# A change to a kernel

A Trainium2 kernel in Tile. Each change is traced through the code before it is run; then its result is given, and at the end why.

## The reference

~~~python
import jax, jax.numpy as jnp
from jax import lax
import numpy as np
D_MODEL = 2048
BATCH = 1
SEQ = 256
DEPTH = 1
MIX_WIDTH = D_MODEL
FOURIER_WIDTH = D_MODEL // 4
FOURIER_GROUPS = 4
FOURIER_GROUP_DIM = FOURIER_WIDTH // FOURIER_GROUPS
RWKV_WIDTH = MIX_WIDTH - FOURIER_WIDTH
RWKV_HEAD_DIM = 64
RWKV_HEADS = RWKV_WIDTH // RWKV_HEAD_DIM
DECAY_LORA = 64
ICLR_LORA = 64
GATE_LORA = 224
D_FF = -(-8 * D_MODEL // (3 * 256)) * 256
ALPHA = (2.0 * DEPTH) ** 0.25
BETA = (8.0 * DEPTH) ** -0.25
LN_EPS = 1e-5
GN_EPS = 64e-5
F_OFF = 0
R_OFF = F_OFF + FOURIER_WIDTH
K_OFF = R_OFF + RWKV_WIDTH
V_OFF = K_OFF + RWKV_WIDTH
G_OFF = V_OFF + RWKV_WIDTH
WF_OFF = G_OFF + GATE_LORA
WB_OFF = WF_OFF + DECAY_LORA
AF_OFF = WB_OFF + DECAY_LORA
AB_OFF = AF_OFF + ICLR_LORA
IN_COLS = AB_OFF + ICLR_LORA
SHIFT_COLS = IN_COLS - R_OFF
kernel_name = "fnet_rwkv7_hybrid_deepnorm_block"
def _layernorm(x, g, b):
    xf = x.astype(jnp.float32)
    mu = jnp.mean(xf, -1, keepdims=True)
    var = jnp.mean(jnp.square(xf - mu), -1, keepdims=True)
    return ((xf - mu) * lax.rsqrt(var + LN_EPS)).astype(x.dtype) * g + b
def _centred_shift(p):
    z = jnp.zeros_like(p[:, :1])
    prev = jnp.concatenate([z, p[:, :-1]], axis=1)
    nxt = jnp.concatenate([p[:, 1:], z], axis=1)
    return 0.5 * (prev + nxt)
def _fourier_mixer(u):
    B, S, _ = u.shape
    ug = u.reshape(B, S, FOURIER_GROUPS, FOURIER_GROUP_DIM).astype(jnp.float32)
    f = jnp.fft.fft2(ug, axes=(1, 3), norm="ortho").real
    return f.reshape(B, S, FOURIER_WIDTH).astype(u.dtype)
def _wkv_scan(r, w, k, v, a, b):
    Bn, H2, N = r.shape[1:]
    def step(state, inp):
        r_t, w_t, k_t, v_t, a_t, b_t = inp
        sa = jnp.einsum('bhij,bhj->bhi', state, a_t)
        state = (state * w_t[:, :, None, :] + sa[..., None] * b_t[:, :, None, :]
                 + v_t[..., None] * k_t[:, :, None, :])
        y_t = jnp.einsum('bhij,bhj->bhi', state, r_t)
        return state, y_t
    s0 = jnp.zeros((Bn, H2, N, N), jnp.float32)
    _, y = lax.scan(step, s0, (r, w, k, v, a, b))
    return y
def _rwkv7_bidir(p, mu_shift, w_up_f, w_up_b, w0_f, w0_b, a_up_f, a_up_b, a0_f, a0_b,
                 g_up, k_k, k_a, r_k, lnx_g, lnx_b):
    B, S, _ = p.shape
    H, N = RWKV_HEADS, RWKV_HEAD_DIM
    p = p + (_centred_shift(p) - p) * mu_shift
    o = lambda off, n: p[..., off - R_OFF: off - R_OFF + n]
    r, k, v = o(R_OFF, RWKV_WIDTH), o(K_OFF, RWKV_WIDTH), o(V_OFF, RWKV_WIDTH)
    g = jax.nn.sigmoid(o(G_OFF, GATE_LORA)) @ g_up
    def decay(wd, up, w0):
        wl = -jax.nn.softplus(-(w0 + jnp.tanh(wd) @ up)) - 0.5
        return jnp.exp(-jnp.exp(wl.astype(jnp.float32)))
    w_f = decay(o(WF_OFF, DECAY_LORA), w_up_f, w0_f)
    w_b = decay(o(WB_OFF, DECAY_LORA), w_up_b, w0_b)
    a_f = jax.nn.sigmoid(a0_f + o(AF_OFF, ICLR_LORA) @ a_up_f)
    a_b = jax.nn.sigmoid(a0_b + o(AB_OFF, ICLR_LORA) @ a_up_b)
    heads = lambda t: t.reshape(B, S, H, N)
    kk = heads(k * k_k).astype(jnp.float32)
    kk = kk / jnp.maximum(jnp.linalg.norm(kk, axis=-1, keepdims=True), 1e-12)
    k_f = k * (1.0 + (a_f - 1.0) * k_a)
    k_b = k * (1.0 + (a_b - 1.0) * k_a)
    flip = lambda t: jnp.flip(t, axis=1)
    f32 = lambda t: heads(t).astype(jnp.float32)
    def both(tf, tb):
        return jnp.swapaxes(jnp.concatenate([tf, flip(tb)], axis=2), 0, 1)
    y = _wkv_scan(both(f32(r), f32(r)), both(f32(w_f), f32(w_b)), both(f32(k_f), f32(k_b)),
                  both(f32(v), f32(v)), both(-kk, -kk),
                  both(kk * f32(a_f), kk * f32(a_b)))
    y = jnp.swapaxes(y, 0, 1)
    y = y[:, :, :H] + flip(y[:, :, H:])
    mu = jnp.mean(y, -1, keepdims=True)
    var = jnp.mean(jnp.square(y - mu), -1, keepdims=True)
    y = ((y - mu) * lax.rsqrt(var + GN_EPS)).reshape(B, S, RWKV_WIDTH).astype(p.dtype)
    y = y * lnx_g + lnx_b
    bonus = jnp.sum(heads(r) * heads(k_f + k_b) * r_k, -1, keepdims=True) * heads(v)
    return (y + bonus.reshape(B, S, RWKV_WIDTH)) * g
def setup_inputs(seed: int = 0) -> dict:
    key = jax.random.key(seed)
    ks = iter(jax.random.split(key, 32))
    L, D, RW = DEPTH, D_MODEL, RWKV_WIDTH
    nrm = lambda shape, scale: jax.random.normal(next(ks), shape, jnp.float32) * scale
    uni = lambda shape, lo, hi: jax.random.uniform(next(ks), shape, jnp.float32, lo, hi)
    x = nrm((BATCH, SEQ, D), 1.0)
    w_in = nrm((L, D, IN_COLS), D ** -0.5)
    w_in = w_in.at[:, :, V_OFF:V_OFF + RW].multiply(BETA)
    return {
        "x": x,
        "w_in": w_in,
        "mu_shift": uni((L, SHIFT_COLS), 0.0, 1.0),
        "w_up_f": nrm((L, DECAY_LORA, RW), 0.1 * DECAY_LORA ** -0.5),
        "w_up_b": nrm((L, DECAY_LORA, RW), 0.1 * DECAY_LORA ** -0.5),
        "w0_f": uni((L, RW), -5.0, 0.0),
        "w0_b": uni((L, RW), -5.0, 0.0),
        "a_up_f": nrm((L, ICLR_LORA, RW), ICLR_LORA ** -0.5),
        "a_up_b": nrm((L, ICLR_LORA, RW), ICLR_LORA ** -0.5),
        "a0_f": nrm((L, RW), 0.1),
        "a0_b": nrm((L, RW), 0.1),
        "g_up": nrm((L, GATE_LORA, RW), GATE_LORA ** -0.5),
        "k_k": 0.85 + nrm((L, RW), 0.02),
        "k_a": 1.0 + nrm((L, RW), 0.02),
        "r_k": nrm((L, RWKV_HEADS, RWKV_HEAD_DIM), 0.1),
        "lnx_g": 1.0 + nrm((L, RW), 0.02),
        "lnx_b": nrm((L, RW), 0.02),
        "w_out": nrm((L, MIX_WIDTH, D), BETA * MIX_WIDTH ** -0.5),
        "ln1_g": 1.0 + nrm((L, D), 0.02),
        "ln1_b": nrm((L, D), 0.02),
        "w_ffn_gate": nrm((L, D, D_FF), BETA * D ** -0.5),
        "w_ffn_up": nrm((L, D, D_FF), BETA * D ** -0.5),
        "w_ffn_down": nrm((L, D_FF, D), BETA * D_FF ** -0.5),
        "ln2_g": 1.0 + nrm((L, D), 0.02),
        "ln2_b": nrm((L, D), 0.02),
    }
def reference(x, w_in, mu_shift, w_up_f, w_up_b, w0_f, w0_b, a_up_f, a_up_b, a0_f, a0_b,
              g_up, k_k, k_a, r_k, lnx_g, lnx_b, w_out, ln1_g, ln1_b,
              w_ffn_gate, w_ffn_up, w_ffn_down, ln2_g, ln2_b):
    for l in range(DEPTH):
        proj = jnp.einsum('bsd,dc->bsc', x, w_in[l])
        y_fourier = _fourier_mixer(proj[..., F_OFF:R_OFF])
        y_rwkv = _rwkv7_bidir(proj[..., R_OFF:], mu_shift[l], w_up_f[l], w_up_b[l],
                              w0_f[l], w0_b[l], a_up_f[l], a_up_b[l], a0_f[l], a0_b[l],
                              g_up[l], k_k[l], k_a[l], r_k[l], lnx_g[l], lnx_b[l])
        mix = jnp.einsum('bsc,cd->bsd', jnp.concatenate([y_fourier, y_rwkv], -1), w_out[l])
        h = _layernorm(ALPHA * x + mix, ln1_g[l], ln1_b[l])
        ff = jax.nn.silu(h @ w_ffn_gate[l]) * (h @ w_ffn_up[l])
        x = _layernorm(ALPHA * h + ff @ w_ffn_down[l], ln2_g[l], ln2_b[l])
    return x
_drawn_inputs = setup_inputs
def setup_inputs(seed=0):
    import zlib
    import numpy as np
    out = dict(_drawn_inputs(seed))
    spreads = {}
    factors = {'w_up_f': 8.0,
     'w_up_b': 8.0,
     'a0_f': 8.0,
     'a0_b': 8.0,
     'k_k': 40.883,
     'k_a': 8.0,
     'lnx_g': 23.048,
     'lnx_b': 24.503,
     'ln1_g': 7.65,
     'ln1_b': 7.864,
     'ln2_g': 8.277,
     'ln2_b': 8.183}
    for name, (base, spread) in spreads.items():
        noise = np.random.default_rng([zlib.crc32(name.encode()), seed]).standard_normal(out[name].shape)
        drawn = base * np.exp(spread * noise) if base else spread * noise
        out[name] = __import__('jax').numpy.asarray(drawn.astype(out[name].dtype))
    for name, factor in factors.items():
        out[name] = (out[name] * factor).astype(out[name].dtype)
    return out
~~~

## The kernel

This version passes the check below. Parts that the changes do not touch are left out, as marked.

~~~python
import heapq
import math
from contextlib import ExitStack, contextmanager
import numpy as np
import concourse.bass as bass
import concourse.tile as tile
from concourse import mybir
F32 = mybir.dt.float32
F32R = mybir.dt.float32r
AF = mybir.ActivationFunctionType
OP = mybir.AluOpType
PSUM = bass.MemoryType.PSUM
D = 2048
S = 256
KD = D // 128
FW = 512
RW = 1536
NPAIR = RW // 128
DFF = 5632
FT = DFF // 128
ALPHA = 2.0 ** 0.25
LN_EPS = 1e-5
GN_EPS = 64e-5
C1 = -0.5 * math.exp(-0.5)
T_W, T_A, T_G0, T_G1 = 0, 1, 2, 3
T_F = 4
T_R = 8
T_K = 20
T_V = 32
NT = 44
V_MU = 0
# ... lines 32 to 35 left out
V_KK = V_A0B + 12
V_KA = V_KK + 12
V_RK = V_KA + 12
V_LG = V_RK + 12
V_LB = V_LG + 12
NV = V_LB + 12
def view(t, off, dims, parts=None):
    base = t if parts is None else t[parts[0]:parts[1]]
    return bass.AP(tensor=base.tensor, offset=base.offset + off, ap=[list(base.ap[0])] + [list(d) for d in dims])
class Queue:
    def __init__(self, prog, name, engine):
        self.prog, self.name, self.engine = prog, name, engine
    def __getattr__(self, method):
        return lambda *a, **k: self.prog.add(self, method, a, k)
class Program:
    def __init__(self, nc):
        self.nc = nc
        self.ops, self.tiles, self.bias, self.fusing = [], {}, 0, None
        self.act, self.dve, self.pool = Queue(self, "act", nc.scalar), Queue(self, "dve", nc.vector), Queue(self, "pool", nc.gpsimd)
        self.pe, self.sp = Queue(self, "pe", nc.tensor), Queue(self, "sp", nc.sync)
    @contextmanager
    def ahead(self, n):
        self.bias, old = n, self.bias
        yield
        self.bias = old
    @contextmanager
    def fused(self):
        self.fusing = len(self.ops)
        yield
        self.fusing = None
    @contextmanager
    def together(self):
        n = len(self.ops)
        yield
        group = [k for k in range(n, len(self.ops)) if self.ops[k]["q"] is self.pe]
        preds = sorted({p for k in group for p in self.ops[k]["preds"] if p < n})
        for k in group:
            self.ops[k]["preds"] = preds + [p for p in self.ops[k]["preds"] if p >= n]
    @staticmethod
    def region(ap):
        dims, t = [list(d) for d in ap.ap], ap.tensor
        if bass.MemoryType.PSUM in str(t._space):
# ... lines 78 to 101 left out
    @staticmethod
    def count(ap):
        n = 1
        for _, k in list(ap.ap)[1:]:
            n *= k
        return n
    def cost(self, eng, method, outs, ins, k, args):
        n = max(self.count(x) for x in outs + ins)
        psum = any(bass.MemoryType.PSUM in str(x.tensor._space) for x in outs + ins if hasattr(x.tensor, "_space"))
        ptrs = sum(1 for x in ins if self.count(x) == 1) if n > 1 else 0
        if eng == "pe":
            n, m = self.count(outs[0]), self.count(ins[0])
            if ins[0].dtype == F32R:
                return max(107, n / 2.4 + 3)
            if method == "transpose":
                return 109 if m == 128 and ins[0].ap[0][1] == 128 else 56
            return max(m, n) * 4 / 2.4 * (1.0 if max(m, n) > 64 else 0.76) + 3 if m != 32 else 30
        if eng == "act":
            return 54 + 0.833 * n + 93 * ptrs + (40 if not psum else 0)
        if eng == "pool":
            return (40 if method == "memset" else 147) + (0.9 if method == "memset" else 2.15) * n + 150 * ptrs
        if eng == "sp":
            return max(500, 4 * self.count(outs[0]) * list(outs[0].ap)[0][1] / 360)
        if method == "reciprocal":
            return 65 + 6.5 * n
        half = method in ("tensor_copy", "tensor_scalar") and not psum
        return 69 + (0.52 if half else 1.04) * n + 60 * ptrs
    @staticmethod
    def mode(out, a):
        return a.ap[0][1], 128 if a.ap[0][1] == 128 and out.ap[0][1] > 64 else out.ap[0][1]
    def add(self, queue, method, args, kw):
        aps = [x for x in list(args) + list(kw.values()) if hasattr(x, "tensor") and hasattr(x, "ap")]
        outs = [kw["out"]] if "out" in kw else aps[:1]
        ins = [x for x in aps if x is not outs[0]]
# ... lines 136 to 169 left out
    LAT = ((143, 131, 159, 270, 124), (128, 127, 155, 256, 120), (75, 74, 102, 250, 67), (197, 200, 200, 0, 190),
           (1900, 1900, 1900, 2000, 1900))
    TICK = 10240 / 3
    TILING, TABLE = 11000.0, 3000.0
    def clock(self, t, c, rows):
        left, now = c, t
        while left > 1e-9:
            k = int(now // self.TICK)
            rate = 1.0 if self.columns.get(k - 1, 0) >= 3060 else 0.5
            d = min(left / rate, (k + 1) * self.TICK - now + 1e-6)
            self.columns[k] = self.columns.get(k, 0) + d * rate * 2.4 * rows
            left -= d * rate
            now += d
        return now - t
# ... lines 184 to 260 left out
class Ring:
    def __init__(self, pool, name, shape, n, dt=F32):
        self.tiles, self.at = [pool.tile(shape, dt, name=f"{name}{j}", tag=f"{name}{j}", bufs=1) for j in range(n)], 0
    def next(self):
        self.at += 1
        return self.tiles[(self.at - 1) % len(self.tiles)]
HEAD = ((0, 64), (64, 128))
INCL = (0, [[261, 2], [65, 4], [1, 64]])
EXCL = (1, [[259, 2], [65, 4], [1, 64]])
AHEAD = 1e6
ORDER = (2, 3, 4, 5, 6, 0, 1, 7)
FOURIER = 0
APART = 2
TRIES = [(w, h) for w in (10, 20, 35, 50, 70, 100, 150) for h in (0, 250, 500, 1000, 1500, 2000, 3000)]
def body(ctx, tc, i, out):
    nc = tc.nc
    pr = Program(nc)
    act, dve, pool, pe, sp = pr.act, pr.dve, pr.pool, pr.pe, pr.sp
    ctx.enter_context(tc.manual_schedule())
    consts = ctx.enter_context(tc.tile_pool(name="consts", bufs=1))
    psum = ctx.enter_context(tc.tile_pool(name="psum", bufs=1, space=PSUM))
    dram = ctx.enter_context(tc.tile_pool(name="dram", bufs=1, space=bass.MemoryType.DRAM))
# ... lines 283 to 286 left out
    mm, sc, ch = (Ring(psum, n, [128, 512], k) for n, k in (("mm", 2), ("sc", 2), ("ch", 3)))
# ... lines 288 to 291 left out
    ybank = Ring(psum, "yb", [128, 512], 1)
    def weights(src, spare=[]):
        raw = raws.next()
        sp.dma_start(out=raw, in_=src)
        parts = []
        for j in range(2):
            hi, lo = spare.pop() if spare else (his.next(), los.next())
            half = raw[:, j * 512:(j + 1) * 512]
            act.copy(hi, half)
            dve.tensor_tensor(lo, half, hi.bitcast(F32), op=OP.subtract)
            parts.append((hi, lo))
        return parts
    def products(acc, parts, k0, src):
        for k in range(4 * len(parts)):
            (hi, lo), ks = parts[k // 4], slice(k % 4 * 128, k % 4 * 128 + 128)
            pe.matmul(acc, hi[:, ks], src[:, k0 + k, :], start=k0 + k == 0, stop=False)
            pe.matmul(acc[:, S:2 * S], lo[:, ks], src[:, k0 + k, 0:S], start=False, stop=k0 + k == 15)
    def const(name, shape):
        t = consts.tile(shape, F32, name=name)
        sp.dma_start(out=t, in_=i[name])
        return t
    def col(base, j):
        return vec[:, base + j:base + j + 1]
    ws = Ring(consts, "w", [128, 2, 2, 4, 128], 3)
    mx = mixer.enter_context(tc.tile_pool(name="mx", bufs=1))
    xT = consts.tile([128, KD, 2 * S], F32R, name="xT")
    first = [mm.next(), mm.next()]
    with pr.ahead(AHEAD):
        for q in range(4):
            for j in range(2):
                n, k = 2 * q + j, slice(4 * q + 2 * j, 4 * q + 2 * j + 2)
                raw = raws.next()
                sp.dma_start(out=raw[:, 0:512], in_=i["xT"][q][:, j * 512:(j + 1) * 512])
                sp.dma_start(out=raw[:, 512:1024], in_=i["w_in"][(T_W, T_A)[j], q // 2][:, q % 2 * 512:(q % 2 + 1) * 512])
                v, w = raw[:, 0:512].rearrange("p (k s) -> p k s", s=S), raw[:, 512:1024]
                hi, lo = xT[:, k, 0:S], xT[:, k, S:2 * S]
                act.copy(hi, v)
                dve.tensor_tensor(lo, v, hi.bitcast(F32), op=OP.subtract)
                if j == 0:
                    parts = []
                wh, wl = his.next(), los.next()
                act.copy(wh, w)
                dve.tensor_tensor(wl, w, wh.bitcast(F32), op=OP.subtract)
                parts.append((wh, wl))
            for acc, part in zip(first, parts):
                products(acc, [part], 4 * q, xT)
    vec = const("vec", [128, NV])
    hmu = consts.tile([128, 44], F32, name="hmu")
    omm = consts.tile([128, 44], F32, name="omm")
    dve.tensor_scalar(hmu, vec[:, V_MU:V_MU + 44], 0.5, None, op0=OP.mult)
    dve.tensor_scalar(omm, vec[:, V_MU:V_MU + 44], -1.0, 1.0, op0=OP.mult, op1=OP.add)
    hw0 = consts.tile([128, 48], F32, name="hw0")
    dve.tensor_scalar(hw0, vec[:, V_W0F:V_W0F + 48], 0.5, None, op0=OP.mult)
    hka = consts.tile([128, 12], F32, name="hka")
    omka = consts.tile([128, 12], F32, name="omka")
    dve.tensor_scalar(hka, vec[:, V_KA:V_KA + 12], 0.5, None, op0=OP.mult)
    dve.tensor_scalar(omka, vec[:, V_KA:V_KA + 12], -0.5, 1.0, op0=OP.mult, op1=OP.add)
    eps = consts.tile([128, 2], F32, name="eps")
    dve.memset(eps[:, 0:1], LN_EPS)
    dve.memset(eps[:, 1:2], GN_EPS)
    def project(wsrc, tl, src):
        if first:
            return first.pop(0)
        acc = mm.next()
        for h in range(2):
            products(acc, weights(wsrc[tl, h]), 8 * h, src)
        return acc
    def ring(name, shape, n, dt=F32):
        return Ring(mx, name, shape, n, dt)
    pps = ring("pp", [128, S + 2], 2)
    pss = ring("ps", [128, S], 1)
    for t in pps.tiles:
        pool.memset(t[:, 0:S + 2:S + 1], 0.0)
    def evac(acc, dst):
        act.copy(dst, acc[:, S:2 * S])
        dve.tensor_tensor(dst, acc[:, 0:S], dst, op=OP.add)
    def shifted(tl, dst):
        acc = project(i["w_in"], tl, xT)
        p, s = pps.next(), pss.next()
        evac(acc, p[:, 1:S + 1])
        dve.tensor_tensor(s, p[:, 0:S], p[:, 2:S + 2], op=OP.add)
        act.activation(dst, p[:, 1:S + 1], AF.Copy, scale=omm[:, tl:tl + 1])
        dve.scalar_tensor_tensor(dst, s, hmu[:, tl:tl + 1], dst, op0=OP.mult, op1=OP.add)
    lora = mx.tile([128, 2, S], F32, name="lora")
    low = mx.tile([128, 2, 2, S], F32R, name="low")
    for j, tl in enumerate((T_W, T_A)):
        t = lora[:, j, :]
        shifted(tl, t)
        if tl == T_W:
            act.activation(t, t, AF.Tanh)
        for d in range(2):
            (a0, a1), (b0, b1) = HEAD[d], HEAD[1 - d]
            act.copy(low[a0:a1, d, j, :], t[a0:a1])
            dve.tensor_tensor(low[b0:b1, d, j, :], t[a0:a1], low[a0:a1, d, j, :].bitcast(F32), op=OP.subtract)
    for j, tl in enumerate((T_G0, T_G1)):
        t = lora[:, j, :]
        shifted(tl, t)
        act.activation(t, t, AF.Tanh, scale=0.5)
        dve.tensor_scalar(t, t, 0.5, 0.5, op0=OP.mult, op1=OP.add)
    ident = const("ident", [128, 128])
    ones2 = const("ones2", [128, 128])
# ... lines 393 to 395 left out
    R = {n[0]: ring(*n) for n in (
        ("up", [128, 4, 128], 1), ("uh", [128, 4, 128], 1, F32R), ("ul", [128, 4, 128], 1, F32R),
        ("upg", [128, 2, 128], 1), ("k", [128, S], 1), ("th", [128, 2, S], 1), ("ta", [128, 2, S], 1),
        ("e", [128, 2, 4, 65], 1), ("f", [128, 2, 4, 65], 1), ("dec", [128, 4, 2], 3),
        ("kx", [128, S], 1), ("sq", [128, S], 1), ("kk", [128, S], 1), ("r", [128, S], 1),
        ("bs", [128, S], 2), ("xb", [128, 2, 4, 3, 64], 1), ("ar", [128, 2, 4, 3, 64], 3), ("bg", [128, 2 * S], 1),
        ("bk", [128, 2, 8, 64], 3), ("v", [128, S], 3), ("sv", [128, 4, 2, 2, 64], 2), ("wt", [128, 256], 1),
        ("wx", [128, 256], 1), ("to", [128, 256], 1),
        ("mt", [128, 32, 32], 1), ("tt", [128, 8, 32], 1), ("tmp", [128, 128], 1),
        ("ti", [128, 8, 128], 2), ("t1", [128, 4, 32], 1), ("v1s", [128, 4, 32], 1), ("gs", [128, 128], 1),
        ("sd", [128, 2, 64], 1), ("bst", [128, 4, 6], 1), ("mv", [128, 4, 2], 1), ("rs", [128, 4], 1),
        ("yn", [128, 4, 64], 1), ("ym", [128, S], 1), ("mr", [128, S], 1))}
    mix = [dram.tile([128, S], F32, name=f"mix{k}") for k in range(KD)]
    md = [dram.tile([128, 256], F32, name=f"md{j}") for j in range(2)]
    for t in R["ar"].tiles:
        pool.memset(t[64:128, :, :, 1, :], 0.0)
        pool.memset(t[0:64, :, :, 2, :], 0.0)
    for t in R["ti"].tiles:
        pool.memset(t, 0.0)
    for d, (b0, b1) in enumerate(HEAD[::-1]):
        pool.memset(R["ul"].tiles[0][b0:b1, 2 * d:2 * d + 2, :].bitcast(F32), 0.0)
    def both(t):
        return t.rearrange("p (c t) -> p c t", t=64)[:, None].to_broadcast([128, 2, 4, 64])
    def split(t):
        return t.rearrange("p d (c t) -> p d c t", t=64)
    def prepare(p):
# ... lines 422 to 427 left out
        for d, (a0, a1) in enumerate(HEAD):
# ... lines 429 to 437 left out
        e, f, dec = R["e"].next(), R["f"].next(), R["dec"].next()
        ef, ff = e.rearrange("p d c t -> p d (c t)"), f.rearrange("p d c t -> p d (c t)")
        for j in range(2):
            pool.memset(view(e, 260 * j + 64 * (1 - j), [[65, 4]]), 0.0)
        dve.tensor_scalar(view(e, *INCL), split(th), C1, C1, op0=OP.mult, op1=OP.add)
        dve.tensor_tensor_scan(ff[:, 0, ::-1], rmask, ef[:, 0, ::-1], 0.0, op0=OP.mult, op1=OP.add)
        dve.tensor_tensor_scan(ff[:, 1, :], rmask, ef[:, 1, :], 0.0, op0=OP.mult, op1=OP.add)
        act.activation(e, f, AF.Exp)
        act.activation(f, f, AF.Exp, scale=-1.0)
        pool.tensor_copy(dec[:, :, 0], e[:, 0, :, 0])
        pool.tensor_copy(dec[:, :, 1], e[:, 1, ::-1, 64])
        kd, kx, sq, kk = (R[n].next() for n in ("th", "kx", "sq", "kk"))
        dve.tensor_scalar(kd, ta, hka[:, p:p + 1], omka[:, p:p + 1], op0=OP.mult, op1=OP.add)
        pool.tensor_tensor(kd, kd, k[:, None, :].to_broadcast([128, 2, S]), op=OP.mult)
        act.activation(kx, k, AF.Copy, scale=col(V_KK, p))
        act.activation(sq, kx, AF.Square)
        n2 = sc.next()
        pe.matmul(n2[:, 0:S], ones2, sq, start=True, stop=True)
        act.activation(sq, n2[:, 0:S], AF.Sqrt)
        dve.tensor_scalar(sq, sq, 1e-12, None, op0=OP.max)
        dve.reciprocal(sq, sq)
        dve.tensor_tensor(kk, kx, sq, op=OP.mult)
        dve.scalar_tensor_tensor(sq, kx, -0.5, sq, op0=OP.mult, op1=OP.mult)
        ar, xb = R["ar"].next(), R["xb"].next()
        dve.tensor_tensor(ar[:, :, :, 0, :], both(kk), view(f, *INCL), op=OP.mult)
        dve.scalar_tensor_tensor(ta, ta, 1.0, sq[:, None, :].to_broadcast([128, 2, S]), op0=OP.add, op1=OP.mult)
        dve.tensor_tensor(xb[:, :, :, 0, :], split(ta), view(e, *EXCL), op=OP.mult)
        pool.tensor_tensor(xb[:, :, :, 1, :], split(kd), view(e, *EXCL), op=OP.mult)
        act.copy(xb[64:128, :, :, 2, :], xb[64:128, :, :, 0, :])
        r, bs = R["r"].next(), R["bs"].next()
        shifted(T_R + p, r)
        for h, (a0, a1) in enumerate(HEAD):
            rb = r[a0:a1].rearrange("p (c t) -> p c t", t=64)[:, None].to_broadcast([64, 2, 4, 64])
            dve.tensor_tensor(ar[a0:a1, :, :, 1 + h, :], rb, view(f, *EXCL, parts=(a0, a1)), op=OP.mult)
        pool.tensor_tensor(bs, kd[:, 0, :], kd[:, 1, :], op=OP.add)
        dve.scalar_tensor_tensor(bs, bs, col(V_RK, p), r, op0=OP.mult, op1=OP.mult)
        w = ws.next()
        for d in (1, 0):
            for h, (a0, a1) in enumerate(HEAD):
                s = sc.next()
                for c in range(4):
                    xv = xb[a0:a1, d, c, h:h + 2, :].rearrange("p a b -> p (a b)")
                    av = ar[a0:a1, d, c, 0:2 + h:1 + h, :]
                    pe.matmul(s[:, c * 128:(c + 1) * 128], xv, av, start=True, stop=True)
                dve.tensor_tensor(w[:, d, h, :, :], s.rearrange("p (c t) -> p c t", t=128),
                                  smask[:, d:d + 1, :].to_broadcast([128, 4, 128]), op=OP.mult)
        return dict(dec=dec, ar=ar, bs=bs, w=w, xb=xb)
    def tokens(st):
        bk, xb = R["bk"].next(), st["xb"]
        for h, (a0, a1) in enumerate(HEAD):
            tp = sc.next()
            for d in range(2):
                for c in range(4):
                    q = d * 4 + c
                    xv = xb[a0:a1, d, c, h:h + 2, :].rearrange("p a b -> p (a b)")
                    pe.transpose(tp[:, q * 64:(q + 1) * 64], xv, ident[a0:a1, a0:a1])
            act.copy(bk[:, h, :, :].rearrange("p q c -> p (q c)"), tp)
        st["bk"] = bk
    def values(p, st):
        v, sv = R["v"].next(), R["sv"].next()
        shifted(T_V + p, v)
        vp = ch.next()
        for m in range(2):
            pe.transpose(vp[:, m * 128:(m + 1) * 128], v[:, m * 128:(m + 1) * 128], ident)
        for h in range(2):
            a0, a1 = HEAD[h]
            b0, b1 = HEAD[1 - h]
            for j in range(2):
                src = vp[64 * j:64 * j + 64, 0:S].rearrange("p (m h i) -> p m h i", h=2, i=64)[:, :, h, None, :]
                act.copy(sv[b0:b1, j:4:2, :, h, :], src.to_broadcast([64, 2, 2, 64]))
            pool.memset(view(sv, h * 64, [[3 * 256 + 128, 2], [1, 64]], parts=(a0, a1)), 0.0)
        st.update(v=v, sv=sv)
# ... lines 510 to 532 left out
        def solved(d, a):
            return view(to, 16 * d, [[4, 4], [32, 8], [1, 4]], parts=(a, a + 32))
        def blocks(t):
            return t.rearrange("p c (m g) -> p c m g", g=4)
# ... lines 537 to 559 left out
        for h, (a0, a1) in enumerate(HEAD):
            act.copy(w[a0:a1, :, h, :, 0:64], ar[a0:a1, :, :, 0, :])
        st["ti"] = ti
    def recur(p, st):
        w, ar, bk, sv, ti, dec = (st[n] for n in ("w", "ar", "bk", "sv", "ti", "dec"))
        y = ybank.next()
        for c in range(4):
# ... lines 567 to 569 left out
            for d in range(2):
                for h, (a0, a1) in enumerate(HEAD):
                    pe.matmul(g[a0:a1, d * 64:d * 64 + 64], w[:, d, h, cd[d], 0:64], sv[:, cd[d], d, h, :], start=True, stop=True)
            act.copy(gs, g[:, 0:128])
            if not first:
                for h in range(2):
                    for d in range(2):
                        o0, cb = 64 * (cd[d] % 2), (cd[d] // 2) * 128 + h * 64
                        pe.matmul(y[o0:o0 + 64, cb:cb + 64], ar[:, d, cd[d], 1 + h, :], sv[:, cd[d], d, h, :],
                                  start=False, stop=False)
            if c in (1, 2):
                sd = R["sd"].next()
                for h, (a0, a1) in enumerate(HEAD):
                    for d in range(2):
                        act.activation(sd[a0:a1, d, :], sv[a0:a1, cd[d], d, h, :], AF.Copy, scale=dec[a0:a1, c + 1, d:d + 1])
            u = nar.next()
            for d in range(2):
                pe.matmul(u[:, d * 64:d * 64 + 64], ti[:, d * 4 + cd[d], :], gs[:, d * 64:d * 64 + 64], start=True, stop=True)
            for h, (a0, a1) in enumerate(HEAD):
                dst = view(sv, cd[0] * 256 + h * 64, [[(cd[1] - cd[0]) * 256 + 128, 2], [1, 64]], parts=(a0, a1))
                (act.copy if h == 0 else dve.tensor_copy)(dst, u[a0:a1, 0:128].rearrange("p (d i) -> p d i", i=64))
            if c < 3:
                s = nar.next()
                for d in range(2):
                    for h, (a0, a1) in enumerate(HEAD):
                        pe.matmul(s[a0:a1, d * 64:d * 64 + 64], bk[:, h, d * 4 + cd[d], :], sv[:, cd[d], d, h, :],
                                  start=True, stop=True)
                for d in range(2):
                    for h, (a0, a1) in enumerate(HEAD):
                        dst, ps, dc = sv[a0:a1, cd[d] + 1 - 2 * d, d, h, :], s[a0:a1, d * 64:d * 64 + 64], dec[a0:a1, c + 1, d:d + 1]
                        if first:
                            dve.tensor_scalar(dst, ps, dc, None, op0=OP.mult)
                        else:
                            dve.scalar_tensor_tensor(dst, ps, dc, sd[a0:a1, d, :], op0=OP.mult, op1=OP.add)
            for h in range(2):
                for d in range(2):
                    o0, cb = 64 * (cd[d] % 2), (cd[d] // 2) * 128 + h * 64
                    pe.matmul(y[o0:o0 + 64, cb:cb + 64], w[:, d, h, cd[d], 64:128], sv[:, cd[d], d, h, :],
                              start=first and h == 0, stop=c == 3 and h == 1)
        bp, gp, bg, up = ch.next(), ch.next(), R["bg"].next(), R["upg"].next()
        sp.dma_start(out=up, in_=i["lora_up"][p, :, 4:6])
        pe.matmul(bp, ones2, st["bs"], start=True, stop=True)
        with pr.fused():
            for j in range(2):
                pe.matmul(gp, up[:, j, :], lora[:, j, :], start=j == 0, stop=j == 1)
        act.copy(bg[:, 0:S], bp)
        act.copy(bg[:, S:2 * S], gp)
        bst, mv, rs, yn, ym = (R[n].next() for n in ("bst", "mv", "rs", "yn", "ym"))
        yv = y[:, 0:256].rearrange("p (s n) -> p s n", n=64)
        for j in range(4):
            dve.bn_stats(bst[:, j, :], yv[:, j, :])
        for j in range(4):
            dve.bn_aggr(mv[:, j, :], bst[:, j, :])
        act.activation(rs, mv[:, :, 1], AF.Sqrt, bias=eps[:, 1:2])
        dve.reciprocal(rs, rs)
        for j in range(4):
            dve.tensor_scalar(yn[:, j, :], yv[:, j, :], mv[:, j, 0:1], rs[:, j:j + 1], op0=OP.subtract, op1=OP.mult)
        yt = ch.next()
        for j in range(2):
            pe.transpose(yt[:, j * 128:(j + 1) * 128], yn[:, 2 * j:2 * j + 2, :].rearrange("p a b -> p (a b)"), ident)
        act.activation(ym, yt[:, 0:S], AF.Identity, scale=col(V_LG, p), bias=col(V_LB, p))
        v = st["v"]
        pool.tensor_tensor(bg[:, 0:S], bg[:, 0:S], v, op=OP.mult)
        pool.tensor_tensor(ym, ym, bg[:, 0:S], op=OP.add)
        pool.tensor_tensor(ym, ym, bg[:, S:2 * S], op=OP.mult)
        sp.dma_start(out=mix[4 + p], in_=ym)
    fin = [dram.tile([128, S], F32, name=f"fin{g}") for g in range(4)]
    def fourier_in():
        for g in range(4):
            acc, u = project(i["w_in"], T_F + g, xT), R["mr"].next()
            evac(acc, u)
            sp.dma_start(out=fin[g], in_=u)
    def fourier():
        ctab = R["f"].next().rearrange("p d c t -> p (d c t)")[:, 0:516].rearrange("p (a b s) -> p a b s", a=2, b=2)
        dtab = R["k"].next()[:, 0:130]
        ta = R["ta"].next().rearrange("p a b -> p (a b)")
        uc, even = ta[:, 0:260], ta[0:65, 260:389]
        sp.dma_start(out=ctab, in_=i["dft_s"])
        sp.dma_start(out=dtab, in_=i["dft_d"])
        low_half = [R[n].next() for n in ("kx", "sq", "kk", "r")]
        high_half = R["xb"].next().rearrange("p a b c d -> p (a b c d)")
        th, e = R["th"].next(), R["e"].next().rearrange("p d c t -> p (d c t)")
        us = [th[:, j, :] for j in range(2)] + [e[:, j * S:(j + 1) * S] for j in range(2)]
        for g, u in enumerate(us):
            sp.dma_start(out=u, in_=fin[g])
            a, f = sc.next(), sc.next()
            for t in range(2):
                pe.matmul(a[:, t * 130:(t + 1) * 130], u[:, t * 128:(t + 1) * 128], dtab, start=True, stop=True)
            act.copy(uc, a[:, 0:260])
            for n in range(2):
                for t in range(2):
                    pe.matmul(f[0:65, n * S:n * S + 129], uc[:, t * 130 + n * 65:t * 130 + n * 65 + 65], ctab[:, n, t, :],
                              start=t == 0, stop=t == 1)
            act.copy(even, f[0:65, 0:129])
            odd, ms = f[0:65, S:S + 129], (low_half[g][0:65], high_half[0:65, g * S:(g + 1) * S])
            for m, ops in zip(ms, ((OP.add, OP.subtract), (OP.subtract, OP.add))):
                dve.tensor_tensor(m[:, 0:129], even, odd, op=ops[0])
                dve.tensor_tensor(m[:, 255:128:-1], even[:, 1:128], odd[:, 1:128], op=ops[1])
            sp.dma_start(out=mix[g][0:65], in_=ms[0])
            sp.dma_start(out=mix[g][65:128], in_=ms[1][1:64])
# ... lines 670 to 679 left out
    for t in range(2):
        sp.dma_start(out=zs[t], in_=i["x"][t * 128:(t + 1) * 128, :])
    def tokens_out(wsrc, lhs, banks, extra, order, spare, finish, midway=lambda: None):
        size, last, keep = len(order) // 4, order[-1][0], (len(spare) + len(his.tiles)) // 2
        left = {(q, t): size for q in range(4) for t in range(2)}
        begun = set()
        for n, ks in enumerate([[s] for s in order[:-keep]] + [order[-keep:]]):
# ... lines 687 to 717 left out
    loads = [R[n].tiles[0][:, j, :] for n in ("ta", "th") for j in range(2)]
    for n, k in enumerate(2 * kp + j for kp in ORDER for j in range(2)):
        m = loads[n % 4]
        sp.dma_start(out=m, in_=mix[k])
        act.copy(xT[:, k, 0:S], m)
        dve.tensor_tensor(xT[:, k, S:2 * S], m, xT[:, k, 0:S].bitcast(F32), op=OP.subtract)
    lst, lmv, lrs = ([consts.tile([128] + s, F32, name=f"{n}{t}") for t in range(2)]
                     for n, s in (("lst", [5, 6]), ("lmv", [2]), ("lrs", [3])))
    banks = [mm.tiles, chain[0:2], [chain[2], ybank.tiles[0]], sc.tiles]
    def moments(t, n):
        mv, rs = lmv[t], lrs[t]
        dve.bn_aggr(mv, lst[t][:, 0:n, :])
        act.activation(rs[:, 0:1], mv[:, 1:2], AF.Sqrt, bias=eps[:, 0:1])
        dve.tensor_scalar(rs[:, 1:2], mv[:, 0:1], -1.0, None, op0=OP.mult)
        dve.reciprocal(rs[:, 0:1], rs[:, 0:1])
        dve.tensor_tensor(rs[:, 2:3], rs[:, 0:1], rs[:, 1:2], op=OP.mult)
    def normalise(z, t, g, b, way):
        mean, rs = lmv[t][:, 0:1], lrs[t]
        if way == "dve":
            dve.scalar_tensor_tensor(z, z, mean, g, op0=OP.subtract, op1=OP.mult)
            dve.scalar_tensor_tensor(z, z, rs[:, 0:1], b, op0=OP.mult, op1=OP.add)
        elif way == "shared":
            act.activation(z, z, AF.Identity, bias=rs[:, 1:2])
            dve.scalar_tensor_tensor(z, z, rs[:, 0:1], g, op0=OP.mult, op1=OP.mult)
            pool.tensor_tensor(z, z, b, op=OP.add)
        else:
            act.activation(z, z, AF.Identity, scale=rs[:, 0:1], bias=rs[:, 2:3])
            pool.tensor_tensor(z, z, g, op=OP.mult)
            pool.tensor_tensor(z, z, b, op=OP.add)
    def row(name, cs):
        return i[name][None, cs].to_broadcast([128, cs.stop - cs.start])
    g1, b1 = ws.tiles[2].rearrange("p a b c d -> p (a b c d)"), [t.rearrange("p a b c -> p (a b c)") for t in R["bk"].tiles[0:2]]
# ... lines 750 to 763 left out
    def rows():
        sp.dma_start(out=g1, in_=row("ln1_g", slice(0, D)))
        for h in range(2):
            sp.dma_start(out=b1[h], in_=row("ln1_b", slice(h * 1024, (h + 1) * 1024)))
# ... lines 768 to 773 left out
    ahead = []
    def apart(acc, parts, t):
        two = lambda a: a.rearrange("p (n s) -> p n s", s=S)[:, :, t * 128:(t + 1) * 128]
        for k in range(8):
            (hi, lo), ks = parts[k // 4], slice(k % 4 * 128, k % 4 * 128 + 128)
            pe.matmul(two(acc), hi[:, ks], two(xT[:, k, :]), start=k == t == 0, stop=False)
            pe.matmul(two(acc)[:, 1], lo[:, ks], two(xT[:, k, :])[:, 0], start=False, stop=False)
# ... lines 781 to 791 left out
    ffn = ctx.enter_context(tc.tile_pool(name="ffn", bufs=1))
    fes = [Ring(ffn, f"fe{j}", [128, S], 2) for j in range(2)]
    h1 = ffn.tile([128, FT, 2, S], F32R, name="h1")
    gt = ffn.tile([128, 2, 1024], F32, name="gt")
# ... lines 796 to 798 left out
    for f in range(FT):
        for h in range(2) if f >= 2 else ():
            for j in range(2):
                products(accs[f][j], ahead.pop(0) if ahead else weights(i["w_gu"][2 * f + j, h]), 8 * h, xT)
        parts = []
        for j, acc in enumerate(accs[f]):
            e = fes[j].next()
            evac(acc, e)
            parts.append(e)
        act.activation(parts[0], parts[0], AF.Silu)
        pool.tensor_tensor(parts[0], parts[0], parts[1], op=OP.mult)
        act.copy(h1[:, f, 0, :], parts[0])
        pool.tensor_tensor(h1[:, f, 1, :], parts[0], h1[:, f, 0, :].bitcast(F32), op=OP.subtract)
    act.activation(lrs[0][:, 0:1], parts[0][:, 0:1], AF.Sqrt, scale=0.0, bias=eps[:, 0:1])
    order = [(q, k) for q in range(4) for k in range(FT // 2)]
    spare = [(xT[:, k, :], xT[:, k + 1, :]) for k in range(0, KD, 2)]
    def second_norm(t):
        for j in range(4):
            cs = slice(j * 512, (j + 1) * 512)
            normalise(zs[t][:, cs], t, g2[:, cs], b2[:, cs], ("dve", "shared")[j % 2])
            sp.dma_start(out=out[t * 128:(t + 1) * 128, cs], in_=zs[t][:, cs])
    tokens_out(i["w_down"], lambda k: (h1[:, k, 0, :], h1[:, k, 1, :]), banks, mm.tiles[0], order, spare, second_norm)
    pr.flush(TRIES)
def _constants():
    p = np.arange(128)
# ... lines 824 to 882 left out
def kernel(**inputs):
    import concourse.bacc as bacc
    from concourse.bass_utils import run_bass_kernel_spmd
    host = _layout(inputs)
    nc = bacc.Bacc("TRN2", target_bir_lowering=False, num_devices=1)
    ins = {n: nc.dram_tensor(f"in_{n}_dram", v.shape, F32, kind="ExternalInput").ap() for n, v in host.items()}
    out = nc.dram_tensor("out_0_dram", (S, D), F32, kind="ExternalOutput").ap()
    with tile.TileContext(nc) as tc, ExitStack() as ctx:
        body(ctx, tc, ins, out)
    r = run_bass_kernel_spmd(nc, [{f"in_{n}_dram": v for n, v in host.items()}], core_ids=[0])
    return r.results[0]["out_0_dram"].reshape(1, S, D)
~~~

## The check

Each version is built for the chip and then run in the instruction-level simulator with its race detector on. The run must end, and the outputs must be finite and agree with the reference within bounds. A version can fail by a data race, a semaphore race, a deadlock, NaN or inf, wrong values, a read of memory that it has not written, or a refusal by the build. The simulator fills memory that was never written with NaN and refuses most reads of bytes that still belong to an earlier tile. Tile gives a tile its slot at its first write; tiles of one tag take their slots in the order in which the code first writes them, while other ready work may be reordered; a deadlock over slots is found when the kernel is built.

## Change 1, to the kernel above

~~~diff
--- before.py
+++ after.py
@@ -109,16 +109,20 @@
         n = max(self.count(x) for x in outs + ins)
         psum = any(bass.MemoryType.PSUM in str(x.tensor._space) for x in outs + ins if hasattr(x.tensor, "_space"))
         ptrs = sum(1 for x in ins if self.count(x) == 1) if n > 1 else 0
+        kw_op = k.get("op")
         if eng == "pe":
             n, m = self.count(outs[0]), self.count(ins[0])
             if ins[0].dtype == F32R:
-                return max(107, n / 2.4 + 3)
+                return max(107, n * 0.455)
             if method == "transpose":
-                return 109 if m == 128 and ins[0].ap[0][1] == 128 else 56
-            return max(m, n) * 4 / 2.4 * (1.0 if max(m, n) > 64 else 0.76) + 3 if m != 32 else 30
+                return 109 if m == 128 and ins[0].ap[0][1] == 128 else 56 if ins[0].ap[0][1] == 128 else 30
+            side = 0.5 if ins[0].ap[0][1] == 64 or m == 64 else 1.0
+            return max(m, n) * 4 / 2.4 * side + 3 if m != 32 else 30
         if eng == "act":
             return 54 + 0.833 * n + 93 * ptrs + (40 if not psum else 0)
         if eng == "pool":
+            if kw_op == OP.pow:
+                return 500
             return (40 if method == "memset" else 147) + (0.9 if method == "memset" else 2.15) * n + 150 * ptrs
         if eng == "sp":
             return max(500, 4 * self.count(outs[0]) * list(outs[0].ap)[0][1] / 360)
@@ -306,6 +310,11 @@
             (hi, lo), ks = parts[k // 4], slice(k % 4 * 128, k % 4 * 128 + 128)
             pe.matmul(acc, hi[:, ks], src[:, k0 + k, :], start=k0 + k == 0, stop=False)
             pe.matmul(acc[:, S:2 * S], lo[:, ks], src[:, k0 + k, 0:S], start=False, stop=k0 + k == 15)
+    def summed(acc, parts, k0, src):
+        for k in range(4 * len(parts)):
+            (hi, lo), ks = parts[k // 4], slice(k % 4 * 128, k % 4 * 128 + 128)
+            for w, c in ((hi, 0), (hi, S), (lo, 0)):
+                pe.matmul(acc, w[:, ks], src[:, k0 + k, c:c + S], start=k0 + k == c == 0 and w is hi, stop=k0 + k == 15 and w is lo)
     def const(name, shape):
         t = consts.tile(shape, F32, name=name)
         sp.dma_start(out=t, in_=i[name])
@@ -315,7 +324,7 @@
     ws = Ring(consts, "w", [128, 2, 2, 4, 128], 3)
     mx = mixer.enter_context(tc.tile_pool(name="mx", bufs=1))
     xT = consts.tile([128, KD, 2 * S], F32R, name="xT")
-    first = [mm.next(), mm.next()]
+    first = [mm.next()[:, 0:S], mm.next()[:, 0:S]]
     with pr.ahead(AHEAD):
         for q in range(4):
             for j in range(2):
@@ -334,7 +343,7 @@
                 dve.tensor_tensor(wl, w, wh.bitcast(F32), op=OP.subtract)
                 parts.append((wh, wl))
             for acc, part in zip(first, parts):
-                products(acc, [part], 4 * q, xT)
+                summed(acc, [part], 4 * q, xT)
     vec = const("vec", [128, NV])
     hmu = consts.tile([128, 44], F32, name="hmu")
     omm = consts.tile([128, 44], F32, name="omm")
@@ -346,15 +355,14 @@
     omka = consts.tile([128, 12], F32, name="omka")
     dve.tensor_scalar(hka, vec[:, V_KA:V_KA + 12], 0.5, None, op0=OP.mult)
     dve.tensor_scalar(omka, vec[:, V_KA:V_KA + 12], -0.5, 1.0, op0=OP.mult, op1=OP.add)
-    eps = consts.tile([128, 2], F32, name="eps")
-    dve.memset(eps[:, 0:1], LN_EPS)
-    dve.memset(eps[:, 1:2], GN_EPS)
+    mhalf = consts.tile([128, 4], F32, name="mhalf")
+    dve.memset(mhalf, -0.5)
     def project(wsrc, tl, src):
         if first:
             return first.pop(0)
-        acc = mm.next()
+        acc = mm.next()[:, 0:S]
         for h in range(2):
-            products(acc, weights(wsrc[tl, h]), 8 * h, src)
+            summed(acc, weights(wsrc[tl, h]), 8 * h, src)
         return acc
     def ring(name, shape, n, dt=F32):
         return Ring(mx, name, shape, n, dt)
@@ -368,10 +376,9 @@
     def shifted(tl, dst):
         acc = project(i["w_in"], tl, xT)
         p, s = pps.next(), pss.next()
-        evac(acc, p[:, 1:S + 1])
+        act.activation(p[:, 1:S + 1], acc, AF.Copy, scale=hmu[:, tl:tl + 1])
         dve.tensor_tensor(s, p[:, 0:S], p[:, 2:S + 2], op=OP.add)
-        act.activation(dst, p[:, 1:S + 1], AF.Copy, scale=omm[:, tl:tl + 1])
-        dve.scalar_tensor_tensor(dst, s, hmu[:, tl:tl + 1], dst, op0=OP.mult, op1=OP.add)
+        dve.scalar_tensor_tensor(dst, acc, omm[:, tl:tl + 1], s, op0=OP.mult, op1=OP.add)
     lora = mx.tile([128, 2, S], F32, name="lora")
     low = mx.tile([128, 2, 2, S], F32R, name="low")
     for j, tl in enumerate((T_W, T_A)):
@@ -403,7 +410,7 @@
         ("wx", [128, 256], 1), ("to", [128, 256], 1),
         ("mt", [128, 32, 32], 1), ("tt", [128, 8, 32], 1), ("tmp", [128, 128], 1),
         ("ti", [128, 8, 128], 2), ("t1", [128, 4, 32], 1), ("v1s", [128, 4, 32], 1), ("gs", [128, 128], 1),
-        ("sd", [128, 2, 64], 1), ("bst", [128, 4, 6], 1), ("mv", [128, 4, 2], 1), ("rs", [128, 4], 1),
+        ("sd", [128, 2, 64], 1), ("bst", [128, 4, 6], 1), ("mv", [128, 4, 2], 1), ("rs", [128, 4], 1), ("nt", [128, 4], 1),
         ("yn", [128, 4, 64], 1), ("ym", [128, S], 1), ("mr", [128, S], 1))}
     mix = [dram.tile([128, S], F32, name=f"mix{k}") for k in range(KD)]
     md = [dram.tile([128, 256], F32, name=f"md{j}") for j in range(2)]
@@ -451,13 +458,16 @@
         pool.tensor_tensor(kd, kd, k[:, None, :].to_broadcast([128, 2, S]), op=OP.mult)
         act.activation(kx, k, AF.Copy, scale=col(V_KK, p))
         act.activation(sq, kx, AF.Square)
-        n2 = sc.next()
-        pe.matmul(n2[:, 0:S], ones2, sq, start=True, stop=True)
-        act.activation(sq, n2[:, 0:S], AF.Sqrt)
-        dve.tensor_scalar(sq, sq, 1e-12, None, op0=OP.max)
-        dve.reciprocal(sq, sq)
-        dve.tensor_tensor(kk, kx, sq, op=OP.mult)
-        dve.scalar_tensor_tensor(sq, kx, -0.5, sq, op0=OP.mult, op1=OP.mult)
+        n2, nt, nb = sc.next(), R["nt"].next(), sc.next()
+        for m in range(2):
+            pe.matmul(n2[:, 2 * m:2 * m + 2], sq[:, m * 128:(m + 1) * 128], ones2[:, 0:128:64], start=True, stop=True)
+        dve.tensor_scalar(nt, n2[:, 0:4], 1e-24, None, op0=OP.max)
+        pool.tensor_tensor(nt, nt, mhalf, op=OP.pow)
+        act.copy(sq.rearrange("p (m i) -> p m i", i=64), nt[:, :, None].to_broadcast([128, 4, 64]))
+        for m in range(2):
+            pe.transpose(nb[:, m * 128:(m + 1) * 128], sq[:, m * 128:(m + 1) * 128], ident)
+        dve.tensor_tensor(kk, kx, nb[:, 0:S], op=OP.mult)
+        act.activation(sq, kk, AF.Copy, scale=-0.5)
         ar, xb = R["ar"].next(), R["xb"].next()
         dve.tensor_tensor(ar[:, :, :, 0, :], both(kk), view(f, *INCL), op=OP.mult)
         dve.scalar_tensor_tensor(ta, ta, 1.0, sq[:, None, :].to_broadcast([128, 2, S]), op0=OP.add, op1=OP.mult)
@@ -473,24 +483,24 @@
         dve.scalar_tensor_tensor(bs, bs, col(V_RK, p), r, op0=OP.mult, op1=OP.mult)
         w = ws.next()
         for d in (1, 0):
-            for h, (a0, a1) in enumerate(HEAD):
-                s = sc.next()
-                for c in range(4):
+            pair = [sc.next(), sc.next()]
+            for c in range(4):
+                for h, (a0, a1) in enumerate(HEAD):
                     xv = xb[a0:a1, d, c, h:h + 2, :].rearrange("p a b -> p (a b)")
                     av = ar[a0:a1, d, c, 0:2 + h:1 + h, :]
-                    pe.matmul(s[:, c * 128:(c + 1) * 128], xv, av, start=True, stop=True)
+                    pe.matmul(pair[h][:, c * 128:(c + 1) * 128], xv, av, start=True, stop=True)
+            for h, s in enumerate(pair):
                 dve.tensor_tensor(w[:, d, h, :, :], s.rearrange("p (c t) -> p c t", t=128),
                                   smask[:, d:d + 1, :].to_broadcast([128, 4, 128]), op=OP.mult)
         return dict(dec=dec, ar=ar, bs=bs, w=w, xb=xb)
     def tokens(st):
         bk, xb = R["bk"].next(), st["xb"]
-        for h, (a0, a1) in enumerate(HEAD):
-            tp = sc.next()
-            for d in range(2):
-                for c in range(4):
-                    q = d * 4 + c
-                    xv = xb[a0:a1, d, c, h:h + 2, :].rearrange("p a b -> p (a b)")
-                    pe.transpose(tp[:, q * 64:(q + 1) * 64], xv, ident[a0:a1, a0:a1])
+        pair = [sc.next(), sc.next()]
+        for q in range(8):
+            for h, (a0, a1) in enumerate(HEAD):
+                xv = xb[a0:a1, q // 4, q % 4, h:h + 2, :].rearrange("p a b -> p (a b)")
+                pe.transpose(pair[h][:, q * 64:(q + 1) * 64], xv, ident[a0:a1, a0:a1])
+        for h, tp in enumerate(pair):
             act.copy(bk[:, h, :, :].rearrange("p q c -> p (q c)"), tp)
         st["bk"] = bk
     def values(p, st):
@@ -594,13 +604,15 @@
                     for h, (a0, a1) in enumerate(HEAD):
                         pe.matmul(s[a0:a1, d * 64:d * 64 + 64], bk[:, h, d * 4 + cd[d], :], sv[:, cd[d], d, h, :],
                                   start=True, stop=True)
-                for d in range(2):
-                    for h, (a0, a1) in enumerate(HEAD):
-                        dst, ps, dc = sv[a0:a1, cd[d] + 1 - 2 * d, d, h, :], s[a0:a1, d * 64:d * 64 + 64], dec[a0:a1, c + 1, d:d + 1]
-                        if first:
-                            dve.tensor_scalar(dst, ps, dc, None, op0=OP.mult)
-                        else:
-                            dve.scalar_tensor_tensor(dst, ps, dc, sd[a0:a1, d, :], op0=OP.mult, op1=OP.add)
+                for h, (a0, a1) in enumerate(HEAD):
+                    if first:
+                        dve.tensor_tensor(view(sv, 256 + h * 64, [[256 + 128, 2], [1, 64]], parts=(a0, a1)),
+                                          s[a0:a1, 0:128].rearrange("p (d i) -> p d i", i=64),
+                                          dec[a0:a1, 1, :, None].to_broadcast([64, 2, 64]), op=OP.mult)
+                        continue
+                    for d in range(2):
+                        dve.scalar_tensor_tensor(sv[a0:a1, cd[d] + 1 - 2 * d, d, h, :], s[a0:a1, d * 64:d * 64 + 64],
+                                                 dec[a0:a1, c + 1, d:d + 1], sd[a0:a1, d, :], op0=OP.mult, op1=OP.add)
             for h in range(2):
                 for d in range(2):
                     o0, cb = 64 * (cd[d] % 2), (cd[d] // 2) * 128 + h * 64
@@ -620,8 +632,8 @@
             dve.bn_stats(bst[:, j, :], yv[:, j, :])
         for j in range(4):
             dve.bn_aggr(mv[:, j, :], bst[:, j, :])
-        act.activation(rs, mv[:, :, 1], AF.Sqrt, bias=eps[:, 1:2])
-        dve.reciprocal(rs, rs)
+        dve.tensor_scalar(rs, mv[:, :, 1], GN_EPS, None, op0=OP.add)
+        pool.tensor_tensor(rs, rs, mhalf, op=OP.pow)
         for j in range(4):
             dve.tensor_scalar(yn[:, j, :], yv[:, j, :], mv[:, j, 0:1], rs[:, j:j + 1], op0=OP.subtract, op1=OP.mult)
         yt = ch.next()
@@ -637,7 +649,7 @@
     def fourier_in():
         for g in range(4):
             acc, u = project(i["w_in"], T_F + g, xT), R["mr"].next()
-            evac(acc, u)
+            act.copy(u, acc)
             sp.dma_start(out=fin[g], in_=u)
     def fourier():
         ctab = R["f"].next().rearrange("p d c t -> p (d c t)")[:, 0:516].rearrange("p (a b s) -> p a b s", a=2, b=2)
@@ -727,9 +739,9 @@
     def moments(t, n):
         mv, rs = lmv[t], lrs[t]
         dve.bn_aggr(mv, lst[t][:, 0:n, :])
-        act.activation(rs[:, 0:1], mv[:, 1:2], AF.Sqrt, bias=eps[:, 0:1])
+        dve.tensor_scalar(rs[:, 0:1], mv[:, 1:2], LN_EPS, None, op0=OP.add)
+        pool.tensor_tensor(rs[:, 0:1], rs[:, 0:1], mhalf[:, 0:1], op=OP.pow)
         dve.tensor_scalar(rs[:, 1:2], mv[:, 0:1], -1.0, None, op0=OP.mult)
-        dve.reciprocal(rs[:, 0:1], rs[:, 0:1])
         dve.tensor_tensor(rs[:, 2:3], rs[:, 0:1], rs[:, 1:2], op=OP.mult)
     def normalise(z, t, g, b, way):
         mean, rs = lmv[t][:, 0:1], lrs[t]
@@ -809,7 +821,6 @@
         pool.tensor_tensor(parts[0], parts[0], parts[1], op=OP.mult)
         act.copy(h1[:, f, 0, :], parts[0])
         pool.tensor_tensor(h1[:, f, 1, :], parts[0], h1[:, f, 0, :].bitcast(F32), op=OP.subtract)
-    act.activation(lrs[0][:, 0:1], parts[0][:, 0:1], AF.Sqrt, scale=0.0, bias=eps[:, 0:1])
     order = [(q, k) for q in range(4) for k in range(FT // 2)]
     spare = [(xT[:, k, :], xT[:, k + 1, :]) for k in range(0, KD, 2)]
     def second_norm(t):
~~~

### Trace

1. Hunks in order.
- `cost`: new estimates, `kw_op = k.get("op")`, a pow case.
- `summed`: three N=256 matmuls per k into one [128, 256] accumulator.
- `first` and `project` hand out `mm` tiles cut to `[:, 0:S]`.
- `eps` is replaced by `mhalf` [128, 4] filled with -0.5.
- `shifted`: scale first, then sum neighbours, with `acc` read twice from PSUM.
- Ring `nt` [128, 4] is added in `mx`.
- `prepare`: norm by token-major matmul, pow on the pool queue, PE transposes into `nb`. This takes two `sc` tiles.
- Score matmuls and `tokens` interleave the heads over a pair of `sc` tiles.
- `recur`: the c=0 state writes are merged into one op per head; GroupNorm uses pow.
- `fourier_in`: plain copy. `moments`: pow. The last Sqrt preload is removed.

2. `cost`. These numbers feed only the scheduler's estimate. `k` was unused in the printed old body, and the call sits in left-out lines of `add`. The parameter list `outs, ins, k, args` fits kwargs, which have `.get`; the call itself cannot be seen. No buffer changes here.

3. `summed`, flags by hand. At k0+k=0, (hi, 0) gives `0 == 0 == 0 and w is hi`, so start is True. (hi, 256) gives `0 == 256`, False. (lo, 0) has `w is lo`, so False. At k0+k=7 all are False. At 15, stop is True only for lo, the last issued. So one start clears the bits of the bank, the first matmul overwrites columns 0..255, and 47 more add onto them. The Trainium skill says matmuls without the first flag accumulate where the bit is set, which it is after that first write. Mathematically hi·xhi + hi·xlo + lo·xhi is the same three terms that `evac` added from two halves. Columns 256..511 are neither written nor read, because every reader has the `[:, 0:S]` cut.

4. Opening block: for q=0..3, `summed(acc, [part], 4 * q, xT)` covers k 0–3, 4–7, 8–11, 12–15. Start falls at q=0 and stop at q=3. The two accumulators are different `mm` tiles, so neither start clears the other's bits. `xT[:, k, c:c + S]` with c=256 reads the lo half, written by the `dve.tensor_tensor(lo, ...)` of the same q. Closed by that write.

5. Does anything still expect a 512-wide accumulator? The callers of `project` are `shifted` and `fourier_in`, and both are changed. `evac` remains for the FFN, where `accs` is fed by the untouched `products` and `apart`.

6. `shifted`. p[1..S] = hmu·acc, with edges 0 and S+1 zeroed once by the pool memset. s = hmu·(prev+next), since hmu is per channel and therefore commutes with the token shift. dst = acc·omm + s. With hmu = mu/2 and omm = 1−mu this is the reference's mix. Two readers of one bank: could ACT and DVE read `acc` at the same moment? The second read needs `s`, `s` needs `p`, and `p` is the ACT output, so the reads are chained by data. The final op has one PSUM tensor, one SBUF tensor and a pointer scalar; only one tensor comes from PSUM. `hmu` and `omm` are written before the first call.

7. `mhalf`: `dve.memset(mhalf, -0.5)` comes before any use. All printed `eps` users (`recur`, `moments`, the final preload) are changed. The body of `first_norm` is left out and cannot be checked for a leftover name; the second use of the normalisation goes through `moments`.

8. The norm. `sq` is [128 channels, 256 tokens]. For m=0, lhsT = sq[:, 0:128] and rhs = `ones2[:, 0:128:64]`, columns 0 and 64. Out is [128 tokens, 2]. Are columns 0 and 64 the two head sums? The old code's `ones2` gave per-channel head sums as `ones2.T @ sq`, so column 0 must mark head 0 and column 64 head 1. n2 column 2m+h then holds the sum for token block m, head h. Each of the two starts clears bits over the bank, but each is a complete one-matmul group, so no partial sum is lost and the data stays. All four columns read are written.

9. `dve.tensor_scalar(nt, n2[:, 0:4], 1e-24, ..., max)` moves PSUM to SBUF; 1e-24 is a normal fp32. Then `pool.tensor_tensor(nt, nt, mhalf, op=OP.pow)`: both operands are SBUF [128, 4], as the no-PSUM rule of that engine requires. Is pow accepted there? The Trainium skill does not say; the author gave it a specific 500 ns cost, which suggests an op known to build. The value is max(n2, 1e-24)^-0.5 = 1/max(norm, 1e-12), at most 1e12, finite.

10. Spread and transpose. `sq` viewed as (m i) with i=64 has four groups: group 2m+h takes nt[:, 2m+h]. Rewriting `sq` after the two matmuls read it is a write-after-read that the framework's dependency tracking orders. Transposing columns 128m..128m+127 gives nb[chan, 128m+tok] = nt[tok, 2m + chan//64]. `kk = kx * nb` has one PSUM input. `sq = -0.5*kk` equals the old `kx*-0.5*rnorm`. `ident` is loaded before `prepare` is called. Correct for both blocks.

11. `sc` ring of two tiles: n2 and nb take both slots, then each `pair` takes both. For d=1, pair[0] replaces n2, which DVE has read into `nt`; pair[1] replaces nb, read by the `kk` product. For d=0 the same two banks return after the two masked products read them. These are fixed tiles with overlap tracked, so program order is always a valid order.

12. Interleaved heads: h=0 uses rows 0–63 and h=1 rows 64–127, two row tiles now adjacent in time. The Trainium skill warns that two TensorE writes from different row tiles into one bank collide. Here pair[0] and pair[1] are separate [128, 512] fp32 tiles, one 2 KiB bank each. Between d=1 and d=0 could a bank swap row tiles? Two `next()` calls per d keep parity, so h=0 stays on its bank, with a DVE read in between as well. `tokens` also takes two; the slice from column q·64 ends at 512 at q=7, and `q // 4, q % 4` equals the old d, c. Handovers to unseen users pass through an evacuating read.

13. `recur`, c=0. Old destinations with cd=(0,3): d=0 → sv index 1, 256+64h; d=1 → index 2, 512+128+64h = 640+64h. The difference is 384 = `256 + 128`, base `256 + h*64`. The source splits s into d·64+i. The scale is dec[.., 1, d], broadcast over 64. Partitions are a0:a1 throughout. For c=1, 2 the loop body is the old one. The assignment of `first` and `cd` is left out, but the old uses fix their meaning.

14. GroupNorm: rs = var + GN_EPS, pow -0.5; [128, 4] matches `mhalf`. `moments`: the same on one column with `mhalf[:, 0:1]`; rs[:, 2:3] is computed after both inputs. Variance is non-negative, so no NaN. The removed preload wrote a dummy into lrs[0][:, 0:1], which `moments` overwrites.

15. Space: `nt` adds a few bytes per partition and `mhalf` exceeds `eps` by eight bytes. The total cannot be formed from the printed lines.

16. Weighing: no printed line yields a wrong index, an unordered access or an unwritten read. The riskiest new access is the adjacent row-tile writes, closed by `pair = [sc.next(), sc.next()]`. The residual risk is the acceptance of pow on the pool engine and an unseen `eps` use. The forecast is a pass.

Verdict before the run: it passes the check (chance of passing: 88 in 100).

### Result

The version passed the check. It also gave the right result on a Trainium2 chip.

## Why change 1 passed

A near version gave wrong values:

~~~text
output 0 (1, 256, 2048): relative error 5.058e-01 (under 2e-2 is asked for); farthest at (0, 128, 1878): 4.9209136962890625 for -28.458457946777344
~~~

From that version to this one (the hunks that bear on the fault; one other is left out):

~~~diff
--- before.py
+++ after.py
@@ -588,4 +588,9 @@
                         pe.matmul(y[o0:o0 + 64, cb:cb + 64], ar[:, d, cd[d], 1 + h, :], sv[:, cd[d], d, h, :],
                                   start=False, stop=False)
+            if c in (1, 2):
+                sd = R["sd"].next()
+                for h, (a0, a1) in enumerate(HEAD):
+                    for d in range(2):
+                        act.activation(sd[a0:a1, d, :], sv[a0:a1, cd[d], d, h, :], AF.Copy, scale=dec[a0:a1, c + 1, d:d + 1])
             u = nar.next()
             for d in range(2):
@@ -597,17 +602,16 @@
                 s = nar.next()
                 for d in range(2):
-                    with pr.fused():
-                        for own in (True, False) if c else (False,):
-                            for h, (a0, a1) in enumerate(HEAD):
-                                if own:
-                                    pe.matmul(s[a0:a1, d * 64:d * 64 + 64], ident[a0:a1, a0:a1], sv[a0:a1, cd[d], d, h, :],
-                                              start=True, stop=False)
-                                else:
-                                    pe.matmul(s[a0:a1, d * 64:d * 64 + 64], bk[:, h, d * 4 + cd[d], :], sv[:, cd[d], d, h, :],
-                                              start=first, stop=True)
+                    for h, (a0, a1) in enumerate(HEAD):
+                        pe.matmul(s[a0:a1, d * 64:d * 64 + 64], bk[:, h, d * 4 + cd[d], :], sv[:, cd[d], d, h, :],
+                                  start=True, stop=True)
                 for h, (a0, a1) in enumerate(HEAD):
-                    dst = view(sv, (c + 1) * 256 + h * 64, [[(1 - 2 * c) * 256 + 128, 2], [1, 64]], parts=(a0, a1))
-                    dve.tensor_tensor(dst, s[a0:a1, 0:128].rearrange("p (d i) -> p d i", i=64),
-                                      dec[a0:a1, c + 1, :, None].to_broadcast([64, 2, 64]), op=OP.mult)
+                    if first:
+                        dve.tensor_tensor(view(sv, 256 + h * 64, [[256 + 128, 2], [1, 64]], parts=(a0, a1)),
+                                          s[a0:a1, 0:128].rearrange("p (d i) -> p d i", i=64),
+                                          dec[a0:a1, 1, :, None].to_broadcast([64, 2, 64]), op=OP.mult)
+                        continue
+                    for d in range(2):
+                        dve.scalar_tensor_tensor(sv[a0:a1, cd[d] + 1 - 2 * d, d, h, :], s[a0:a1, d * 64:d * 64 + 64],
+                                                 dec[a0:a1, c + 1, d:d + 1], sd[a0:a1, d, :], op0=OP.mult, op1=OP.add)
             for h in range(2):
                 for d in range(2):
~~~

The passing version holds because the old state is taken before its bytes are reused. In `sv`, rows `a0:a1` of slot `cd[d]` for head h first hold the state. Later in the same trip `dst = view(sv, cd[0] * 256 + h * 64, ...)` receives `u` in those same rows. For c = 1 and 2 the line `act.activation(sd[a0:a1, d, :], sv[a0:a1, cd[d], d, h, :], AF.Copy, scale=dec[a0:a1, c + 1, d:d + 1])` stands before that copy, so the update adds the decayed state.

The near version had no `sd`. After the copy of `u`, it ran a matmul of `ident[a0:a1, a0:a1]` with `sv[a0:a1, cd[d], d, h, :]` as the state term. Program order made that read `u`, so the next state was decay times (u + update).

Its flags and destinations hold: for c = 1 the strides give slots 2 and 1, for c = 2 slots 3 and 0. A finite relative error of 5.058e-01 fits. The farthest token, 128, opens forward chunk 2, the first whose incoming state comes from the c = 1 update; that link is likely, since one element does not isolate it. The rule comes from the code: a value must be read before its bytes are overwritten.

The trace in hindsight. The forecast was right. Step 13 came nearest the real risk: it recounted the merged c = 0 write (base 256 + 64h, step 384, second slot at 640 + 64h) and left c = 1 and 2 to the kept form. It did not name the order of the `sd` copy and the `u` copy, which the near version lost. Step 9 guessed that pow builds on the pool queue; the result settles that, and the `eps` name that step 7 could not rule out in left-out code. Steps 5, 7, 12, 13 and 14 rested partly on left-out lines.

To carry over. When a state update is moved into a matmul accumulation, check that the state operand is read before the same trip overwrites those rows of the shared buffer; correct flags and strides do not show it.
